# A change to a kernel

A Trainium2 kernel in raw Bass. Each change is traced through the code before it is run; then its result is given, and at the end why.

## The inputs

From the reference program:

~~~python
D_MODEL = 1024
BATCH = 1
SEQ = 512
DEPTH = 2
N_MIXERS = 2
N_META = 16
EXPAND = 2
E_POOL = EXPAND * D_MODEL
POOL_WINDOWS = (2, 4, 8, 16)
N_POOL_GROUPS = len(POOL_WINDOWS)
POOL_GROUP_DIM = E_POOL // N_POOL_GROUPS
E_HGRN = EXPAND * D_MODEL
HGRN_HEAD_DIM = 128
N_HGRN_HEADS = E_HGRN // HGRN_HEAD_DIM
CHUNK = 64
PAD_FRONT = (-N_META) % CHUNK
N_POOL_LAYERS = (DEPTH + 1) // 2
N_HGRN_LAYERS = DEPTH // 2
EPS = 1e-6
N_Q_HEADS = 8
N_KV_HEADS = 2
HEAD_DIM = 64
ATTN_WIDTH = N_Q_HEADS * HEAD_DIM
KV_WIDTH = N_KV_HEADS * HEAD_DIM
WINDOW = 128
ATTN_BLOCK = 128
GMLP_GROUPS = 4
GMLP_GROUP_DIM = 128
GMLP_WIDTH = GMLP_GROUPS * GMLP_GROUP_DIM
CHUNK_2 = 128
SPLITS = (ATTN_WIDTH, KV_WIDTH, KV_WIDTH, ATTN_WIDTH,
          GMLP_WIDTH, GMLP_WIDTH, GMLP_WIDTH, D_MODEL, D_MODEL)
IN_WIDTH = sum(SPLITS)
ALPHA = (2 * DEPTH) ** 0.25
BETA = (8 * DEPTH) ** -0.25
LN_EPS = 1e-5
_drawn_inputs = setup_inputs
def setup_inputs(seed=0):
    out = dict(first_inputs(seed))
    for name, value in second_inputs(seed + 1).items():
        if name != "x":
            out[name + "_2"] = value
    return out
def setup_inputs(seed=0):
    import zlib
    import numpy as np
    out = dict(_drawn_inputs(seed))
    spreads = {}
    factors = {'b_in_2': 8.0,
     'attn_sinks_2': 200.0,
     'gmlp_ln_g_2': 53.878,
     'gmlp_ln_b_2': 50.789,
     'w_spatial_2': 3.029,
     'b_spatial_2': 53.983,
     'b_out_2': 2.807,
     'w_branch_attn_2': 4.01}
    for name, (base, spread) in spreads.items():
        noise = np.random.default_rng([zlib.crc32(name.encode()), seed]).standard_normal(out[name].shape)
        drawn = base * np.exp(spread * noise) if base else spread * noise
        out[name] = __import__('jax').numpy.asarray(drawn.astype(out[name].dtype))
    for name, factor in factors.items():
        out[name] = (out[name] * factor).astype(out[name].dtype)
    return out
~~~

## The kernel

This version passes the check below. Parts that the changes do not touch are left out, as marked.

~~~python
from contextlib import ExitStack
import concourse.bass as bass
from concourse import mybir
F32 = mybir.dt.float32
F32R = mybir.dt.float32r
I32 = mybir.dt.int32
ALU = mybir.AluOpType
ACT = mybir.ActivationFunctionType
AX_X = mybir.AxisListType.X
P = 128
D = 1024
KT = D // P
META = 16
SEQ = 512
T = META + SEQ
# ... lines 16 to 20 left out
CH = SEQ // P
LEVELS = 7
MASKED = 5
# ... lines 24 to 27 left out
HD = 64
ATT_SCALE = HD ** -0.5
# ... lines 30 to 77 left out
PB, UB = PA + A_ITERS * A_PIECES, UA + A_ITERS * A_UNITS
B_PIECES, B_STEPS = 20, 24
PC, UC = PB + NG * B_PIECES, UB + NG * B_STEPS
U7, P7 = UB + 8 + 24 * (NG - 2) + 16, PB + 8 + 20 * (NG - 2) + 16
PO2, PO3 = P7 + 8, P7 + 12
LC = U7 + 8 + 8
AC = (U7 + 8) // 2 + 1
def program(nc, a, out):
    with ExitStack() as ctx:
        def sb(name, shape, dt=F32, where=ctx):
            return where.enter_context(nc.sbuf_tensor(name, shape, dt))
        def sem(name):
            return ctx.enter_context(nc.semaphore(name))
        acc = [ctx.enter_context(nc.psum_tensor(f"acc{s}", [P, 2, 512], F32)) for s in range(2)]
        aux = ctx.enter_context(nc.psum_tensor("aux", [P, 2, 512], F32))
        aux2 = ctx.enter_context(nc.psum_tensor("aux2", [P, 2, 512], F32))
        with ExitStack() as before_h:
            h = sb("h", [P, KT, T], where=before_h)
# ... lines 96 to 102 stand in the diff
        xlo = sb("xlo", [P, KT, T], F32R)
        raw = [sb(f"raw{s}", [P, 2048]) for s in range(RAW)]
        whi = [sb(f"whi{s}", [P, 1024], F32R) for s in range(PIECES)]
        wlo = [sb(f"wlo{s}", [P, 1024], F32R) for s in range(PIECES)]
        ident = sb("ident", [P, P])
        vec1 = sb("vec1", [P, N_V1])
        vec2 = sb("vec2", [P, N_V2])
        ones_d = sb("ones_d", [P, P])
        sqs = sb("sqs", [P, 2, T])
        sq = [sqs[:, s, :] for s in range(2)]
        rstd = sb("rstd", [P, T])
        xns = sb("xns", [P, 2, T])
        xn = [xns[:, s, :] for s in range(2)]
        lb = sb("lb", [P, NH])
        oml = sb("oml", [P, NH])
        qbias = sb("qbias", [P, DEPTH * 4])
        with ExitStack() as in_a:
            xt = sb("xt", [P, CH, D], where=in_a)
            mt = sb("mt", [META, D], where=in_a)
# ... lines 122 to 124 left out
            vpad = [sb(f"vpad{s}", [P, META + T], where=in_a) for s in range(2)]
            spad = [sb(f"spad{s}", [P, META + T], where=in_a) for s in range(2)]
# ... lines 127 to 135 left out
        with ExitStack() as in_b:
            fb, kb, qb, ib, gb = [], [], [], [], []
            for p in range(2):
                for bufs, name, w in ((fb, "fb", T), (kb, "kb", T), (qb, "qb", SEQ), (ib, "ib", T),
                                      (gb, "gb", SEQ)):
                    bufs.append([sb(f"{name}{p}{x}", [P, w], where=in_b) for x in range(2)])
            tb = [{m: sb(f"tb{m}_{x}", [P, T // m if m <= META else SEQ // m], where=in_b)
# ... lines 143 to 151 left out
            vtm = [sb(f"vtm{x}", [META, P], where=in_b) for x in range(2)]
            kt = [sb(f"kt{x}", [P, CH - 1, P], where=in_b) for x in range(2)]
            ktm = [sb(f"ktm{x}", [META, P], where=in_b) for x in range(2)]
# ... lines 155 to 160 left out
            masks = sb("masks", [P, P + 64 * MASKED], I32, where=in_b)
# ... lines 162 to 179 left out
        with ExitStack() as made_from:
            qc = sb("qc", [P, 4, SEQ], where=made_from)
# ... lines 182 to 208 left out
        hi_ready, lo_ready, lin_done = sem("hi_ready"), sem("lo_ready"), sem("lin_done")
# ... lines 210 to 213 left out
        vec_full, vec_ready = sem("vec_full"), sem("vec_ready")
        lb_step, lb_exp = sem("lb_step"), sem("lb_exp")
        sq_ready, sq_used, ms_ready = sem("sq_ready"), sem("sq_used"), sem("ms_ready")
        rstd_ready, xn_ready = sem("rstd_ready"), sem("xn_ready")
        xhi_ready, xlo_ready = sem("xhi_ready"), sem("xlo_ready")
        win_step = sem("win_step")
        uhi_ready, ulo_ready = sem("uhi_ready"), sem("ulo_ready")
        siga_ready, ga_ready = sem("siga_ready"), sem("ga_ready")
        zahi_ready, zalo_ready = sem("zahi_ready"), sem("zalo_ready")
        a_zero = sem("a_zero")
        sgb_ready, f_ready, k_ready = sem("sgb_ready"), sem("f_ready"), sem("k_ready")
        snb_ready, qg_ready = sem("snb_ready"), sem("qg_ready")
        vt_full, vt_ready = sem("vt_full"), sem("vt_ready")
        sc_full, sc_done, q_step, k_step = sem("sc_full"), sem("sc_done"), sem("q_step"), sem("k_step")
        kt_full, kt_ready = sem("kt_full"), sem("kt_ready")
        kv_full, st_ready = sem("kv_full"), sem("st_ready")
        o_full, o2_ready, on_ready = sem("o_full"), sem("o2_ready"), sem("on_ready")
        ot_turned, hm_ready, hr_ready = sem("ot_turned"), sem("hm_ready"), sem("hr_ready")
# ... lines 232 to 238 stand in the diff
        apt_full, apt_ready, ao_full = sem("apt_full"), sem("apt_ready"), sem("ao_full")
        ya_ready, yahi_ready, yalo_ready = sem("ya_ready"), sem("yahi_ready"), sem("yalo_ready")
        vgb_ready, vgg_ready, vgn, vgr_ready = (sem("vgb_ready"), sem("vgg_ready"), sem("vgn"),
                                                sem("vgr_ready"))
        mix_full, yg_step = sem("mix_full"), sem("yg_step")
        yghi_ready, yglo_ready = sem("yghi_ready"), sem("yglo_ready")
        m_ready, mhi_ready, mlo_ready = sem("m_ready"), sem("mhi_ready"), sem("mlo_ready")
        ht_full, bo_full, fnw_landed = sem("ht_full"), sem("bo_full"), sem("fnw_landed")
        hrow_ready = sem("hrow_ready")
        brow_landed, res_ready = sem("brow_landed"), sem("res_ready")
        y0_full, y1_full, y0_even, y1_ready = sem("y0_full"), sem("y1_full"), sem("y0_even"), sem("y1_ready")
        ss_ready, ln_ready, std_ready = sem("ss_ready"), sem("ln_ready"), sem("std_ready")
        bn_ready, mu_ready, xg_ready = sem("bn_ready"), sem("mu_ready"), sem("xg_ready")
        x_ready, xt_full, xthi_ready, xtlo_ready = (sem("x_ready"), sem("xt_full"), sem("xthi_ready"),
                                                    sem("xtlo_ready"))
        gb_landed, out_sent = sem("gb_landed"), sem("out_sent")
        passed = {"sp": sem("passed_sp"), "pool": sem("passed_pool"), "dve": sem("passed_dve")}
        def wait_apart(eng, name, *waits):
# ... lines 257 to 267 left out
        def split_hi(act, kind, m, landed, freed):
            act.wait_ge(raw_landed[(m // 2) % RAW], landed)
            if freed is not None:
                act.wait_ge(lin_done, freed)
# ... lines 272 to 280 left out
        def unit(pe, slot, kind, m, half, K, rhs, tokens, k_wait=None, mid=None):
            hi, lo = piece(whi, kind, m), piece(wlo, kind, m)
            cols = slice(128 * half, 128 * half + 128)
            parts = [(0, 0 if rhs is of_xc else META, SEQ)] if tokens == SEQ else [(0, 0, TH), (1, TH, TH)]
            for n, (bank, t0, w) in enumerate(parts):
                for k in range(K):
                    if n == 0 and k_wait is not None:
                        k_wait(k)
                    mm = products(pe, acc[slot][:, bank, 0:w], (hi[:, k, cols], lo[:, k, cols]),
                                  rhs(k, t0, w), k == 0, k == K - 1)
# ... lines 291 to 294 left out
            mm.then_inc(lin_done, 1)
        def of_x(k, t0, w):
            return xhi[:, k, t0:t0 + w], xlo[:, k, t0:t0 + w]
# ... lines 298 to 308 left out
        def square(act, v, k, t0):
            if k >= 2:
                act.wait_ge(sq_used, 8 * v + k - 1)
            act.activation(sq[k % 2][:, 0:T - t0], h[:, k, t0:T], ACT.Square).then_inc(sq_ready, 1)
# ... lines 313 to 315 left out
        def weighted_inverse(dve, v):
            dve.wait_ge(sq_used, 8 * v + 8)
            inverse_vector(dve, v, aux[:, :, 0:TH], halves(rstd[:, :]), EPS, T)
        def norm_tensor(pe, v, tokens, tiles=range(KT)):
            parts = [(1, 0, SEQ)] if tokens == SEQ else [(0, 0, TH), (1, TH, TH)]
            for k in tiles:
                pe.wait_ge(sq_ready, 8 * v + k + 1)
                for bank, t0, w in parts:
                    mm = pe.matmul(aux[:, bank, 0:w], ones_d[:, :], sq[k % 2][:, t0:t0 + w],
# ... lines 325 to 327 left out
            dve.tensor_scalar(dst, src, eps, None, ALU.add).then_inc(ms_ready, 1)
            dve.wait_ge(ms_ready, 2 * v + 1)
            dve.reciprocal(rstd[:, 0:tokens], rstd[:, 0:tokens]).then_inc(ms_ready, 1)
            dve.wait_ge(rstd_ready, v + 1)
        def x_wait(pe, v):
            return lambda k: pe.wait_ge(xlo_ready, 8 * v + k + 1)
        def q_after(pair, level, x):
            return pair * 2 * (LEVELS + 1) + 2 * level + x + 1
        def k_after(pair, level, x, blocks=False):
            return pair * 4 * LEVELS + 4 * (level - 1) + 2 * x + (2 if blocks else 1)
        def at_level(x, par, m):
            whole = fb[par][x] if m == 1 else tb[x][m]
            n_meta = META // m if m <= META else 0
            n_all = n_meta + SEQ // m
            seq = whole[:, n_meta:n_all].rearrange("p (b two) -> p b two", two=2)
            both = whole[:, 0:n_all].rearrange("p (b two) -> p b two", two=2) if m < META else seq
            return both, seq
        def second_halves(ap, m):
            return ap.rearrange("p (b two m) -> p b two m", two=2, m=m)[:, :, 1, :]
# ... lines 347 to 353 stand in the diff
            m = 2 ** (level - 1)
            cols = masks[:, P + 64 * (level - 1):P + 64 * level].rearrange("p (b m) -> p b m", m=m)
            return cols[:, None, :, :].to_broadcast([P, CH, 64 // m, m])
        STEPS = 6 + LEVELS
        STEP_AT = {s + (1 if s < LEVELS + 5 else 2): s for s in range(STEPS)}
        def b_tensor_step(pe, s, pair, par, z=None):
            for x in range(2):
                big, small = aux2[:, x, :], aux[:, x, :]
                if s == 0:
                    pe.wait_ge(on_ready, 1 + 2 * pair)
                    pe.wait_ge(zb_ready, 1 + 2 * pair)
                    for c in range(CH):
                        pe.transpose(big[:, P * c:P * c + P],
                                     ib[par][x][:, META + P * c:META + P * c + P], ident[:, :])
                    pe.transpose(small[0:META, 0:P], ib[par][x][:, 0:META], ident[:, :]).then_inc(vt_full, 1)
                elif s <= LEVELS + 1:
                    level = s - 1
                    if level == 0:
                        pe.wait_ge(k_ready, 1 + 2 * pair + x + 1)
                        pe.wait_ge(qg_ready, 2 + 4 * pair + x + 1)
                        pe.wait_ge(vt_ready, 4 * pair + 2 * x + 2)
                    else:
                        pe.wait_ge(q_step, q_after(pair, level - 1, x))
                        if level > 1:
# ... lines 378 to 387 stand in the diff
                        keys = kb[par][x][:, META + P * c + 32 * n:META + P * c + 32 * n + 32]
                        q = qb[par][x][:, P * c + 32 * n:P * c + 32 * n + 32]
                        if level == 0:
                            dst = small[rows, P * c + 32 * n:P * c + 32 * n + 32]
                        else:
                            q = second_halves(q, m)
                            dst = small[rows, 64 * c + 16 * n:64 * c + 16 * n + 16]
                            dst = dst.rearrange("p (b m) -> p b m", m=m)
                        mm = pe.matmul(dst, keys, q, start=True, stop=True)
                    mm.then_inc(sc_full, 1)
                elif s == LEVELS + 2:
                    pe.wait_ge(k_step, k_after(pair, LEVELS, x))
                    pe.wait_ge(sc_done, 16 * pair + 14 + x + 1)
                    for c in range(CH - 1):
                        pe.transpose(big[:, P * c:P * c + P],
                                     kb[par][x][:, META + P * c:META + P * c + P], ident[:, :])
                    pe.transpose(big[0:META, 3 * P:4 * P], kb[par][x][:, 0:META], ident[:, :])\
                      .then_inc(kt_full, 1)
                elif s == LEVELS + 3:
                    pe.wait_ge(kt_ready, 4 * pair + 2 * x + 2)
                    pe.wait_ge(sc_done, 16 * pair + 14 + x + 1)
                    pe.matmul(small[:, 0:P], ktm[x][:, :], vtm[x][:, :], start=True, stop=True)
                    for c in range(CH - 1):
                        mm = pe.matmul(small[:, P * (c + 1):P * (c + 2)], kt[x][:, c, :], vt[x][:, c, :],
                                       start=True, stop=True)
                    mm.then_inc(kv_full, 1)
                elif s == LEVELS + 4:
                    pe.wait_ge(st_ready, 8 * pair + 4 * x + 4)
                    pe.wait_ge(q_step, q_after(pair, LEVELS, x))
                    for c in range(CH):
                        pe.matmul(big[:, P * c:P * c + P], ab[x][:, c, :], vt[x][:, c, :], start=True,
                                  stop=False)
                        mm = pe.matmul(big[:, P * c:P * c + P], qb[par][x][:, P * c:P * c + P],
                                       st[x][:, c, :], start=False, stop=True)
                    mm.then_inc(o_full, 1)
                else:
                    pe.wait_ge(on_ready, 1 + 2 * pair + x + 1)
                    for c in range(CH):
                        mm = pe.transpose(small[:, P * c:P * c + P], xn[x][:, P * c:P * c + P], ident[:, :])
                    mm.then_inc(ot_turned, 1)
        def b_vector_step(dve, s, pair, par, z=(zhib, zlob)):
            if 1 <= s <= LEVELS + 1:
                level = s - 1
                for x in range(2):
                    dve.wait_ge(sc_full, 16 * pair + 2 * level + x + 1)
                    q = qb[par][x][:, :]
                    if level == 0:
                        dve.tensor_tensor(q, q, fb[par][x][:, META:T], ALU.mult).then_inc(q_step, 1)
                        dve.copy_predicated(ab[x][:, :, :], mask_of(0),
                                            aux[:, x, :].rearrange("p (c t) -> p c t", c=CH))\
                           .then_inc(sc_done, 1)
                        continue
                    dve.wait_ge(sc_done, 16 * pair + 2 * (level - 1) + x + 1)
                    dve.wait_ge(q_step, q_after(pair, level - 1, x))
                    if level > 1:
                        dve.wait_ge(k_step, k_after(pair, level - 1, x, True))
                    m = 2 ** (level - 1)
                    nb = 64 // m
                    blocks = at_level(x, par, m)[1][:, :, 0]
# ... lines 447 to 449 left out
                    if level > MASKED:
                        for n in range(64 // m):
                            rows = slice(2 * m * n, 2 * m * n + m)
                            done = dve.tensor_copy(ab[x][rows, :, 2 * m * n + m:2 * m * (n + 1)],
                                                   aux[rows, x, 0:m * CH].rearrange("p (c t) -> p c t", c=CH))
# ... lines 455 to 457 left out
                    dve.copy_predicated(dst, mask_of(level),
                                        aux[:, x, 0:256].rearrange("p (c b m) -> p c b m", c=CH, m=m))\
                       .then_inc(sc_done, 1)
            elif s == LEVELS + 3:
                for x in range(2):
# ... lines 463 to 465 left out
                    dve.tensor_copy(st[x][:, 0, :], aux[:, x, 0:P]).then_inc(st_ready, 1)
                    for c in range(CH - 1):
                        dve.wait_ge(st_ready, 8 * pair + 4 * x + c + 1)
                        dve.scalar_tensor_tensor(out=st[x][:, c + 1, :], in0=st[x][:, c, :],
                                                 scalar=tb[x][128][:, c:c + 1],
                                                 in1=aux[:, x, P * (c + 1):P * (c + 2)],
# ... lines 472 to 478 left out
            elif s == LEVELS + 5:
                for x in range(2):
                    dve.wait_ge(ot_turned, 2 * pair + x + 1)
                    dve.wait_ge(qg_ready, 2 + 4 * pair + 2 + x + 1)
                    dve.scalar_tensor_tensor(out=og[x][:, :], in0=aux[:, x, :],
                                             scalar=vec1[:, bass.ds(ONW + 2 * pair + x, 1)],
                                             in1=gb[par][x][:, :], op0=ALU.mult, op1=ALU.mult)\
                       .then_inc(zb_ready, 1)
                for x in range(2):
                    dve.wait_ge(zbhi_ready, 2 * pair + x + 1)
                    at = 2 * par + x
                    dve.tensor_tensor(z[1][:, at, :], og[x][:, :], z[0][:, at, :], ALU.subtract)\
                       .then_inc(zblo_ready, 1)
        def b_scalar_step(act, s, pair, par, z=(zhib, zlob)):
            if s == 0:
                for x in range(2):
# ... lines 495 to 497 left out
                    act.activation(vtm[x][:, :], aux[0:META, x, 0:P], ACT.Copy).then_inc(vt_ready, 1)
            elif s == LEVELS + 2:
                for x in range(2):
# ... lines 501 to 503 left out
                    act.activation(ktm[x][:, :], aux2[0:META, x, 3 * P:4 * P], ACT.Copy).then_inc(kt_ready, 1)
# ... lines 505 to 520 left out
            elif s == LEVELS + 5:
                for x in range(2):
                    act.wait_ge(zb_ready, 1 + 2 * pair + x + 1)
                    act.activation(z[0][:, 2 * par + x, :], og[x][:, :], ACT.Copy).then_inc(zbhi_ready, 1)
# ... lines 525 to 537 left out
        def c_base(i):
            return LC + C_STEPS * i
# ... lines 540 to 583 left out
        def freed_c(M):
            i, m = divmod(M - PIECES, C_PIECES)
            return c_base(i) + FREED[m] if M >= PIECES else c_base(0) - PIECES + M + 1
        def of_xc(k, t0, w):
            return xch[:, k, t0:t0 + w], xcl[:, k, t0:t0 + w]
# ... lines 589 to 684 left out
        def _(pool):
            pool.memset(ones_d[:, :], 1.0 / D).then_inc(ones_ready, 1)
            for buf in vpad + spad:
                pool.memset(buf[:, 0:META], 0.0).then_inc(pads_ready, 1)
# ... lines 689 to 691 left out
            with pool.Fori(0, NG) as i:
                for par in range(2):
                    pair = 2 * i + par
                    for level in range(1, LEVELS + 1):
                        for x in range(2):
                            pool.wait_ge(sc_full, 16 * pair + 2 * level + x + 1)
                            if level > 1:
                                pool.wait_ge(k_step, k_after(pair, level - 1, x, True))
                            m = 2 ** (level - 1)
                            both = at_level(x, par, m)[0]
                            n = both.shape[1]
                            k = kb[par][x][:, 0 if m < META else META:T]
                            pool.tensor_tensor(first_halves(k, m), first_halves(k, m),
                                               both[:, :, 1].unsqueeze(2).to_broadcast([P, n, m]), ALU.mult)\
                                .then_inc(k_step, 1)
                            pool.tensor_tensor(tb[x][2 * m][:, 0:n], both[:, :, 0], both[:, :, 1], ALU.mult)\
                                .then_inc(k_step, 1)
            pool.wait_ge(x_ready, 4)
# ... lines 710 to 720 stand in the diff
                        c = m - GA_PIECES
                        v = vn[:, c, :]
                        pool.wait_ge(vgn, 14 * i + 11 + c)
                        pool.tensor_tensor(v, v, gvg[:, :], ALU.mult).then_inc(vn_step, 1)
                        pool.wait_ge(vn_step, 8 * i + 2 * c + 1)
                        pool.tensor_tensor(v, v, bevg[:, :], ALU.add).then_inc(vn_step, 1)
        @block.tensor
        def _(pe):
            pe.wait_ge(const_landed, 16 * 8)
            pe.transpose(aux2[:, 0, 0:N_V1], rows1[:, :], ident[0:N_V1, 0:N_V1]).then_inc(vec_full, 1)
            pe.transpose(aux2[:, 1, 0:N_V2], rows2[:, :], ident[0:N_V2, 0:N_V2]).then_inc(vec_full, 1)
            pe.wait_ge(x_landed, 16 * (CH + 1))
            for k in range(KT):
                pe.wait_ge(acc_done[k % 2], k // 2)
                for c in range(CH):
                    pe.transpose(acc[k % 2][:, 0, P * c:P * c + P], xt[:, c, P * k:P * k + P], ident[:, :])
                pe.transpose(acc[k % 2][:, 1, 0:META], mt[:, P * k:P * k + P], ident[0:META, 0:META])\
                  .then_inc(lin_done, 1)
# ... lines 739 to 743 left out
            with pe.Fori(0, A_ITERS) as i:
                for u, (gg, stage, n, kind, m, half) in enumerate(A_PLAN):
# ... lines 746 to 748 left out
                    if stage == "grp":
                        rhs = lambda k, t0, w: (uhi[:, k, t0:t0 + w], ulo[:, k, t0:t0 + w])
                        k_wait = (lambda k: pe.wait_ge(ulo_ready, 4 * G + k + 1)) if n == 0 else None
                    elif stage == "out":
                        rhs = lambda k, t0, w: (zhia[:, k, t0:t0 + w], zloa[:, k, t0:t0 + w])
# ... lines 754 to 773 left out
            def b_out(g, u0h, p0):
                z = lambda k, t0, w: (zhib[:, k, :], zlob[:, k, :])
# ... lines 776 to 789 left out
            def g2_part(c, j):
# ... lines 791 to 793 left out
                for n in range(4):
                    pe.matmul(dst[:, P * n:P * n + P], h[:, 4 * j + n, META + P * c:META + P * c + P],
                              ident[:, :], start=(n == 0), stop=False, is_transpose=True)
                for k in range(GT):
# ... lines 798 to 802 left out
                    hi, lo = piece(whi, "vg", m), piece(wlo, "vg", m)
                    mm = products(pe, dst, (zhib[:, k, P * c:P * c + P], zlob[:, k, P * c:P * c + P]),
                                  (hi[:, k % 2, :], lo[:, k % 2, :]), False, k == GT - 1 and c >= 2)
                    if c == 1 and k % 2 == 1:
                        mm.then_inc(lin_done, 1)
                if c >= 2 and j == 1:
                    mm.then_inc(ht_full, 1)
            def g3_part(dst, c, j, tiles, first, last):
                for k in tiles:
# ... lines 812 to 815 left out
                    hi, lo = piece(whi, "vg", m), piece(wlo, "vg", m)
                    mm = products(pe, dst[:, j, :], (zh[:, P * c:P * c + P], zl[:, P * c:P * c + P]),
                                  (hi[:, k % 2, :], lo[:, k % 2, :]), first and k == tiles[0],
                                  last and k == tiles[-1])
                    if c == CH - 1 and k % 2 == 1:
                        mm.then_inc(lin_done, 1)
# ... lines 822 to 830 left out
            def turn(b, c):
                pe.wait_ge(x_ready, 4 * b + c + 1)
                pe.wait_ge(xtlo_ready, 4 * b + c)
                dst = aux2 if b else aux
                for k in range(KT):
                    mm = pe.transpose(dst[:, k // 4, P * (k % 4):P * (k % 4) + P],
                                      xr[:, c, P * k:P * k + P], ident[:, :])
                mm.then_inc(xt_full, 1)
            for j in range(2):
                g3_part(aux2, 2, j, (0, 1), True, False)
            for c in range(3):
                for j in range(2):
                    mm = g3_part(aux2 if c == 2 else acc[c], c, j, (2, 3), False, True)
                mm.then_inc(bo_full, 1)
            turn(0, 0)
            pe.wait_ge(hrow_ready, 1)
            for j in range(2):
                g3_part(aux2, 3, j, (0, 1, 2, 3), True, True)
                if j == 0:
                    turn(0, 1)
            def att_tensor(i, s):
                base = 16 * i
                if s < len(ATT):
# ... lines 854 to 866 stand in the diff
                    pe.wait_ge(apt_ready, 1 + base + s - 1)
                    for x in range(2):
                        for kb_ in range(0 if b else 1, 2):
                            mm = pe.transpose(aux2[:, 0, P * (2 * x + kb_):P * (2 * x + kb_ + 1)],
                                              pr[(s - 1) % 2][:, x, P * kb_:P * kb_ + P], ident[:, :])
                    mm.then_inc(apt_full, 1)
                if 2 <= s:
                    p, b = ATT[s - 2]
# ... lines 875 to 883 stand in the diff
                                           start=(kb_ == (0 if b else 1)), stop=(kb_ == 1))
                    mm.then_inc(ao_full, 1)
            def side_tensor(i, what, n):
                if what == "vtc":
                    pe.wait_ge(acc_done[1], c_done(i, 5))
                    for c in range(CH):
                        mm = pe.transpose(aux2[:, 0, P * c:P * c + P], vf[:, P * c:P * c + P], ident[:, :])
                    mm.then_inc(vtc_full, 1)
                elif what == "ws":
                    pe.wait_ge(lc_landed, 96 * i + 96)
                    for g in range(4):
                        mm = pe.transpose(aux2[:, 1, P * g:P * g + P], ws[:, g, :], ident[:, :])
                    mm.then_inc(ws_full, 1)
                elif what == "att":
                    if n == 0:
                        pe.wait_ge(vtc_ready, i + 1)
                    att_tensor(i, n)
                else:
                    pe.wait_ge(vn_step, 8 * i + 8)
                    pe.wait_ge(yg_step, 1 + 12 * i + max(3 * n - 2, 0))
                    for c in range(CH):
                        mm = pe.matmul(aux[:, 1, P * c:P * c + P], vn[:, c, P * n:P * n + P], wst[:, n, :],
                                       start=True, stop=True)
                    mm.then_inc(mix_full, 1)
            def q_part(i, u, half):
                M = C_PIECES * i + u
                hi, lo = piece(whi, "k8", M), piece(wlo, "k8", M)
# ... lines 911 to 915 left out
                t0 = 2 * P * half
                for k in range(KT):
                    mm = products(pe, acc[u % 2][:, u // 2, t0:t0 + 2 * P], (hi[:, k, :], lo[:, k, :]),
                                  of_xc(k, t0, 2 * P), k == 0, k == KT - 1)
                if half:
                    mm.then_inc(lin_done, 1)
            def wo_first(i):
                for s in range(2):
                    pe.wait_ge(acc_done[s], c_done(i, WO_UNIT + s) - 1)
                for q in range(4):
                    M = C_PIECES * i + WO_PIECE + q
                    hi, lo = piece(whi, "vg", M), piece(wlo, "vg", M)
                    pe.wait_ge(lo_ready, PC + M + 1 + CREDIT)
                    for c in range(CH):
                        for kk in range(2):
# ... lines 931 to 933 left out
                            mm = products(pe, acc[c // 2][:, c % 2, :],
                                          (mhi[:, k, P * c:P * c + P], mlo[:, k, P * c:P * c + P]),
                                          (hi[:, kk, :], lo[:, kk, :]), k == 0, k == KT - 1)
                        if q == 3 and c < CH - 1:
                            mm.then_inc(y0_full, 1)
                    mm.then_inc(lin_done, 1)
            def wo_second(i, c):
                if c >= 2:
                    pe.wait_ge(y1_ready, 4 * i + c - 1)
                for k in range(KT):
                    M = C_PIECES * i + WO_PIECE + 4 + k // 2
                    hi, lo = piece(whi, "vg", M), piece(wlo, "vg", M)
                    if c == 0 and k % 2 == 0:
                        pe.wait_ge(lo_ready, PC + M + 1 + CREDIT)
                    mm = products(pe, aux[:, c % 2, :],
                                  (mhi[:, k, P * c:P * c + P], mlo[:, k, P * c:P * c + P]),
                                  (hi[:, k % 2, :], lo[:, k % 2, :]), k == 0, k == KT - 1)
                    if c == CH - 1 and k % 2 == 1:
                        mm.then_inc(lin_done, 1)
# ... lines 953 to 956 left out
            for i in range(DEPTH):
# ... lines 958 to 962 left out
                for (stage, index, kind, m, half, u), q, side in C_ORDER:
                    if stage == "q":
                        continue
                    M = C_PIECES * i + m
# ... lines 967 to 969 left out
                    if stage == "vg":
                        if q == 0:
                            pe.wait_ge(acc_done[1], c_done(i, u + 1) - 1)
                        hi, lo = piece(whi, kind, M + q), piece(wlo, kind, M + q)
                        for c in range(CH):
                            for kk in range(2):
                                k = 2 * q + kk
                                mm = products(pe, acc[c // 2][:, c % 2, :], of_xc(k, P * c, P),
                                              (hi[:, kk, :], lo[:, kk, :]), k == 0, k == KT - 1)
                        mm.then_inc(lin_done, 1)
                    else:
                        k_wait = None
                        if stage in ("bra", "brg"):
                            y, ready = ((yah, yal), yalo_ready) if stage == "bra" else ((ygh, ygl), yglo_ready)
                            rhs = lambda k, t0, w: (y[0][:, k, :], y[1][:, k, :])
# ... lines 985 to 995 left out
        def _(act):
# ... lines 997 to 1020 left out
            with act.Fori(0, A_ITERS) as i:
                for u, (gg, stage, n, kind, m, half) in enumerate(A_PLAN):
                    G, slot = 2 * i + gg, u % 2
                    if stage != "out":
                        act.wait_ge(lin_done, UA + A_UNITS * i + u + 1)
# ... lines 1026 to 1045 left out
            def b_pair(i, part, process, after):
                pair, u0, p0 = pair_units(i, part)
                par = int(part in ("odd", "last"))
# ... lines 1049 to 1054 left out
                for j, (what, x) in enumerate(PAIR_UNITS):
# ... lines 1056 to 1065 left out
                    elif what == "q":
                        act.wait_ge(f_ready, 2 * pair + x + 1)
                        act.activation(sgb[x][:, 0:SEQ], qb[par][x][:, :], ACT.Sigmoid).then_inc(sgb_ready, 1)
                    elif what == "g":
                        act.wait_ge(qg_ready, 2 + 4 * pair + x + 1)
                        act.activation(sgb[x][:, 0:SEQ], gb[par][x][:, :], ACT.Sigmoid).then_inc(sgb_ready, 1)
                    m = j + AHEAD
                    b_split(p0, m, "k8" if m < 8 else after, u0 + m - 3)
            def b_out_splits(u0, p0, ahead):
                for n in range(1, OUT_UNITS, 2):
                    m = n // 2 + AHEAD
                    if m < 4 or ahead:
                        act.wait_ge(lin_done, u0 + n + 1)
# ... lines 1079 to 1102 left out
            def turned_hi(b, c):
                act.wait_ge(xt_full, 4 * b + c + 1)
                src = aux2 if b else aux
# ... lines 1106 to 1134 left out
            def att_scalar(i, s):
                base = 16 * i
                if s < len(ATT):
                    p, b = ATT[s]
                    lo, z = (0 if b else P), s % 2
                    act.wait_ge(arow, 4 * (base + s) + 4)
                    for x in range(2):
                        act.activation(pr[z][:, x, lo:], sc[z][:, x, lo:], ACT.Exp,
# ... lines 1143 to 1157 left out
            for i in range(DEPTH):
                def bias(col):
                    return vec2[:, NIN2 * i + col:NIN2 * i + col + 1]
                act.wait_ge(lin_done, c_base(i))
# ... lines 1162 to 1170 left out
                rows(bevg[:, :], row("gmlp_ln_b_2", 512))
                rows(bsp[:, :, :].rearrange("p g t -> p (g t)"),
                     a["b_spatial_2"].rearrange("l g t -> l (g t)")[i:i + 1, :].to_broadcast([P, 512]))
                rows(sinks[:, :], row("attn_sinks_2", 8))
                for (stage, index, kind, m, half, u), q, side in C_ORDER:
                    slot, n = u % 2, index % 4
                    psum = acc[slot][:, u // 2 if stage == "q" else 0, :]
                    b = bias(COL2[stage] + index) if stage in COL2 else None
                    step = STEP_OF[stage, index] - (3 - q if stage == "vg" else 0)
                    if stage not in ("bra", "brg"):
                        act.wait_ge(lin_done, c_base(i) + step)
                    if stage == "q":
                        act.activation(qc[:, n, :], psum, ACT.Identity, scale=ATT_SCALE,
                                       bias=qbias[:, 4 * i + n:4 * i + n + 1]).then_inc(acc_done[slot], 1)
                    elif stage in ("k", "v"):
                        act.activation((kf if stage == "k" else vf)[:, :], psum, ACT.Identity, bias=b)\
                           .then_inc(acc_done[slot], 1)
                        if stage == "k":
# ... lines 1189 to 1195 stand in the diff
                    elif stage == "u":
                        act.activation(ug[:, n, :], psum, ACT.Gelu, bias=b).then_inc(acc_done[slot], 1)
                    elif stage in ("ga", "gg"):
                        if index == 4:
                            act.wait_ge(mlo_ready, 8 * i + 4)
                        act.activation((gac if stage == "ga" else ggc)[:, n, :], psum, ACT.Sigmoid, bias=b)\
                           .then_inc(acc_done[slot], 1)
                    for what, s in side:
                        if what == "att":
                            att_scalar(i, s)
                    for what, s in side:
                        if what == "att":
                            att_scalar_turned(i, s)
                        elif what == "vtc":
                            act.wait_ge(vtc_full, i + 1)
                            act.activation(vtc[:, :, :], aux2[:, 0, :].rearrange("p (c d) -> p c d", c=CH),
                                           ACT.Copy).then_inc(vtc_ready, 1)
                        elif what == "mix":
# ... lines 1214 to 1228 left out
                    M = m + q + AHEAD
# ... lines 1230 to 1235 left out
                if i < DEPTH - 1:
                    M = C_PIECES * (i + 1)
# ... lines 1238 to 1253 left out
        def _(dve):
# ... lines 1255 to 1284 left out
            for k in range(KT):
                dve.wait_ge(lin_done, k + 1)
                dve.tensor_copy(h[:, k, META:T], acc[k % 2][:, 0, :])
                dve.tensor_copy(h[:, k, 0:META], acc[k % 2][:, 1, 0:META]).then_inc(acc_done[k % 2], 1)
# ... lines 1289 to 1302 left out
            with dve.Fori(0, A_ITERS) as i:
                for u, (gg, stage, n, kind, m, half) in enumerate(A_PLAN):
                    G, slot = 2 * i + gg, u % 2
                    done = UA // 2 + (A_UNITS // 2) * i + u // 2 + 1
                    if stage != "out":
                        dve.wait_ge(lin_done, UA + A_UNITS * i + u + 1)
                    if stage == "v":
# ... lines 1310 to 1313 left out
                        dve.tensor_tensor(halves(v[:, META:META + T]), acc_all(slot), halves(rstd[:, :]),
# ... lines 1315 to 1318 left out
                        def shifted(buf, by):
                            return buf[:, META - by:META - by + T]
# ... lines 1321 to 1331 left out
                        dve.tensor_tensor(spad[1][:, META:2 * META], spad[1][:, META:2 * META],
# ... lines 1333 to 1355 left out
                    else:
                        dve.wait_ge(lin_done, UA + A_UNITS * i + u + 1)
# ... lines 1358 to 1370 left out
            dve.memset(aux[:, :, :], 0.0)
            def b_pair(i, part, process, after):
                pair, u0, p0 = pair_units(i, part)
                par = int(part in ("odd", "last"))
# ... lines 1375 to 1380 left out
                def finish(j):
                    what, x = PAIR_UNITS[j]
                    col = bass.ds(2 * pair + x, 1)
                    if what == "f":
                        dve.wait_ge(sgb_ready, 6 * pair + x + 1)
                        dve.tensor_scalar(fb[par][x][:, :], sgb[x][:, :], oml[:, col], lb[:, col],
                                          ALU.mult, ALU.add).then_inc(f_ready, 1)
                        dve.wait_ge(snb_ready, 2 * pair + x + 1)
                        dve.tensor_scalar(kb[par][x][:, :], snb[x][:, :], oml[:, col], None, ALU.mult)\
                           .then_inc(k_ready, 1)
                    elif what in "qg":
                        dve.wait_ge(sgb_ready, 6 * pair + (3 if what == "q" else 5) + x)
                        dst = (qb if what == "q" else gb)[par][x]
                        dve.tensor_tensor(dst[:, :], dst[:, :], sgb[x][:, 0:SEQ], ALU.mult)\
                           .then_inc(qg_ready, 1)
                for j, (what, x) in enumerate(PAIR_UNITS):
                    side()
                    dve.wait_ge(lin_done, u0 + j + 1)
                    if what in "fi":
                        dst = (snb if what == "f" else ib[par])[x]
# ... lines 1401 to 1404 left out
                    else:
                        dst = (qb if what == "q" else gb)[par][x]
                        dve.tensor_tensor(dst[:, :], acc[x][:, 0, :], rstd[:, META:T], ALU.mult)\
# ... lines 1408 to 1418 left out
            def b_out(u0, p0, ahead):
                for n in range(OUT_UNITS):
                    dve.wait_ge(lin_done, u0 + n + 1)
                    dve.tensor_tensor(h[:, n, META:T], acc[n % 2][:, 0, :], h[:, n, META:T], ALU.add)\
# ... lines 1423 to 1444 left out
            def turned_lo(b, c):
                dve.wait_ge(xthi_ready, 4 * b + c + 1)
                src = aux2 if b else aux
# ... lines 1448 to 1450 left out
            def h_row(c):
# ... lines 1452 to 1454 left out
                else:
                    dve.wait_ge(lin_done, LC)
# ... lines 1457 to 1488 left out
            def y_first(i, c):
                if c < CH - 1:
                    dve.wait_ge(y0_full, 3 * i + c + 1)
                else:
                    dve.wait_ge(lin_done, c_base(i) + WO_LIN + 4)
# ... lines 1494 to 1500 left out
            def y_second(i, c):
                if c < CH - 1:
                    dve.wait_ge(y1_full, 3 * i + c + 1)
                else:
                    dve.wait_ge(lin_done, c_base(i + 1))
                row = xr[:, c, 512:1024]
                dve.tensor_tensor(row, aux[:, c % 2, :], row, ALU.add).then_inc(y1_ready, 1)
# ... lines 1508 to 1513 left out
                if c == 0:
                    dve.wait_ge(gb_landed, 32 * i + 32)
                dve.scalar_tensor_tensor(out=xr[:, c, :], in0=xr[:, c, :], scalar=lnst[:, c, 12:13], in1=lng,
                                         op0=ALU.subtract, op1=ALU.mult).then_inc(xg_ready, 1)
                dve.wait_ge(xg_ready, 4 * i + c + 1)
                dve.wait_ge(std_ready, 4 * i + 4 + c + 1)
                dve.scalar_tensor_tensor(out=xr[:, c, :], in0=xr[:, c, :], scalar=lnst[:, c, 15:16], in1=lnb,
                                         op0=ALU.mult, op1=ALU.add).then_inc(x_ready, 1)
            def residual(i, c):
                if c == 0:
                    dve.wait_ge(brow_landed, 16 * i + 16)
                dve.scalar_tensor_tensor(out=xr[:, c, :], in0=xr[:, c, :], scalar=ALPHA, in1=brow,
                                         op0=ALU.mult, op1=ALU.add).then_inc(res_ready, 1)
            def att_vector(i, s):
                base = 16 * i
                if s < len(ATT):
                    p, b = ATT[s]
                    lo, z = (0 if b else P), s % 2
                    dve.wait_ge(asc_full, base + s + 1)
                    for x in range(2):
                        dve.scalar_tensor_tensor(out=sc[z][:, x, lo:], in0=nd[:, lo:], scalar=SLOPES[2 * p + x],
                                                 in1=aux[:, 0, 2 * P * x + lo:2 * P * (x + 1)],
                                                 op0=ALU.mult, op1=ALU.add).then_inc(asc_ready, 1)
                    dve.wait_ge(asc_ready, 1 + 2 * (base + s) + 2)
                    dve.tensor_reduce(sm[z][:, 0, :], sc[z][:, :, lo:], AX_X, ALU.max).then_inc(arow, 1)
                    dve.wait_ge(arow, 4 * (base + s) + 1)
                    sink = sinks[:, 2 * p:2 * p + 2]
                    dve.tensor_tensor(sm[z][:, 1, :], sm[z][:, 0, :], sink, ALU.max).then_inc(arow, 1)
                    dve.wait_ge(arow, 4 * (base + s) + 2)
                    dve.tensor_scalar(sm[z][:, 2, :], sm[z][:, 1, :], -1.0, None, ALU.mult).then_inc(arow, 1)
                    dve.tensor_tensor(sm[z][:, 3, :], sink, sm[z][:, 1, :], ALU.subtract).then_inc(arow, 1)
            def att_vector_norm(i, s):
                base = 16 * i
                if s < len(ATT):
                    p, b = ATT[s]
                    lo, z = (0 if b else P), s % 2
                    dve.wait_ge(aexp, 3 * (base + s) + 3)
                    dve.tensor_tensor(sm[z][:, 6, :], sm[z][:, 4, :], sm[z][:, 5, :], ALU.add).then_inc(aprob, 1)
                    dve.wait_ge(aprob, 4 * (base + s) + 1)
                    dve.reciprocal(sm[z][:, 7, :], sm[z][:, 6, :]).then_inc(aprob, 1)
                    dve.wait_ge(aprob, 4 * (base + s) + 2)
                    for x in range(2):
                        dve.tensor_scalar(pr[z][:, x, lo:], pr[z][:, x, lo:], sm[z][:, 7, x:x + 1], None,
                                          ALU.mult).then_inc(aprob, 1)
# ... lines 1558 to 1565 left out
            def mix_vector(i, g):
                y, w0 = xn[g % 2][:, 0:SEQ], 12 * i + 3 * g
                dve.wait_ge(mix_full, 4 * i + g + 1)
                dve.tensor_tensor(y.rearrange("p (c t) -> p c t", c=CH),
                                  aux[:, 1, :].rearrange("p (c t) -> p c t", c=CH),
# ... lines 1571 to 1595 left out
            def c_split(M):
                kind = C_KIND[M % C_PIECES]
                dve.wait_ge(raw_landed[(M // 2) % RAW], 4 * PC + 16 * (M // 4 + 1))
                dve.wait_ge(lin_done, freed_c(M))
                dve.tensor_copy(piece(whi, kind, M), raw_view(kind, M)).then_inc(hi_ready, 1)
            for i in range(DEPTH):
                for (stage, index, kind, m, half, u), q, side in C_ORDER:
                    slot, n = u % 2, index % 4
                    psum = acc[slot][:, 0, :]
                    step = c_base(i) + STEP_OF[stage, index]
# ... lines 1606 to 1611 left out
                    elif stage == "vg" and q == 3:
                        dve.wait_ge(lin_done, step)
# ... lines 1614 to 1617 left out
                    elif stage == "bra":
                        dve.wait_ge(lin_done, step)
                        dve.tensor_tensor(gac[:, n, :], psum, gac[:, n, :], ALU.mult).then_inc(acc_done[slot], 1)
                    elif stage == "brg":
                        dve.wait_ge(lin_done, step)
# ... lines 1623 to 1632 left out
                    M = m + q + AHEAD
# ... lines 1634 to 1658 left out
                M = C_PIECES * i
# ... lines 1660 to 1686 left out
def shape_constants(np):
# ... lines 1688 to 1694 left out
    for level in range(MASKED):
        m = 2 ** level
# ... lines 1697 to 1718 left out
~~~

## The check

Each version is built for the chip and then run in the instruction-level simulator with its race detector on. The run must end, and the outputs must be finite and agree with the reference within bounds. A version can fail by a data race, a semaphore race, a deadlock, NaN or inf, wrong values, a read of memory that it has not written, or a refusal by the build. The simulator fills memory that was never written with NaN and refuses most reads of bytes that still belong to an earlier tile.

## Change 1, to the kernel above

~~~diff
--- before.py
+++ after.py
@@ -96,7 +96,7 @@
         with ExitStack() as in_h:
             mhi = sb("mhi", [P, KT, SEQ], F32R, where=in_h)
         with ExitStack() as in_h:
-            kc = [sb(f"kc{n}", [P, 2, SEQ], where=in_h) for n in range(2)]
+            kc = [sb(f"kc{n}", [P, SEQ], where=in_h) for n in range(2)]
             vn = sb("vn", [P, CH, 512], where=in_h)
         sb("h_room", [P, KT, T])
         xhi = sb("xhi", [P, KT, T], F32R)
@@ -232,7 +232,7 @@
         zb_ready, zbhi_ready, zblo_ready = sem("zb_ready"), sem("zbhi_ready"), sem("zblo_ready")
         lc_landed, ws_full, ws_ready = sem("lc_landed"), sem("ws_full"), sem("ws_ready")
         sigc_ready, kd_landed = sem("sigc_ready"), sem("kd_landed")
-        kz_ready, vn_step = sem("kz_ready"), sem("vn_step")
+        vn_step = sem("vn_step")
         vtc_full, vtc_ready = sem("vtc_full"), sem("vtc_ready")
         asc_full, asc_ready, arow = sem("asc_full"), sem("asc_ready"), sem("arow")
         aexp, aprob = sem("aexp"), sem("aprob")
@@ -347,7 +347,8 @@
         def first_halves(ap, m):
             return ap.rearrange("p (b two m) -> p b two m", two=2, m=m)[:, :, 0, :]
         def unmasked(level):
-            return [(c, n) for c in range(CH) for n in range(64 >> (level - 1))] if level > MASKED else []
+            return [(c, n, r) for c in range(CH) for n in range(64 >> (level - 1))
+                    for r in range(0, 2 ** (level - 1), 32)] if level > MASKED else []
         def mask_of(level):
             if level == 0:
                 return masks[:, None, 0:P].to_broadcast([P, CH, P])
@@ -378,10 +379,10 @@
                             pe.wait_ge(k_step, k_after(pair, level - 1, x))
                         pe.wait_ge(sc_done, 16 * pair + 2 * (level - 1) + x + 1)
                     m = 2 ** (level - 1) if level else None
-                    for c, n in unmasked(level):
-                        s0, t0 = P * c + 2 * m * n, P * c + 2 * m * n + m
-                        mm = pe.matmul(small[2 * m * n:2 * m * n + m, m * c:m * c + m],
-                                       kb[par][x][:, META + s0:META + s0 + m], qb[par][x][:, t0:t0 + m],
+                    for c, n, r in unmasked(level):
+                        s0, t0 = P * c + 2 * m * n + r, P * c + 2 * m * n + m
+                        mm = pe.matmul(small[2 * m * n + r:2 * m * n + r + 32, m * c:m * c + m],
+                                       kb[par][x][:, META + s0:META + s0 + 32], qb[par][x][:, t0:t0 + m],
                                        start=True, stop=True)
                     for c, n in [(c, n) for c in range(CH) for n in range(4)] if level <= MASKED else []:
                         rows = slice(32 * n, 32 * n + 32)
@@ -710,11 +711,6 @@
             pool.dma_start(nd[:, :], a["c_nd"]).then_inc(c_landed, 16)
             pool.dma_start(causal[:, :], a["c_causal"]).then_inc(c_landed, 16)
             for i in range(DEPTH):
-                pool.wait_ge(lin_done, c_base(i))
-                for kv in range(2):
-                    for x in range(2):
-                        pool.memset(kc[kv][HD * x:HD * x + HD, 1 - x, :], 0.0).then_inc(kz_ready, 1)
-                pool.wait_ge(kz_ready, 4 * i + 4)
                 for m in range(PIECES, WO_PIECE):
                     split_lo(pool, C_KIND[m], C_PIECES * i + m, PC)
                     if GA_PIECES <= m < GA_PIECES + CH:
@@ -854,13 +850,14 @@
                     p, b = ATT[s]
                     if s == 0:
                         pe.wait_ge(kd_landed, 64 * i + 64)
-                        pe.wait_ge(kz_ready, 4 * i + 4)
                         pe.wait_ge(ws_ready, i + 1)
                     pe.wait_ge(asc_ready, 1 + 2 * (base + s))
                     lo = 0 if b else P
-                    pe.matmul(aux[:, 0, :].rearrange("p (x k) -> p x k", x=2)[:, :, lo:],
-                              qc[:, p, P * b:P * b + P], kc[p // 2][:, :, P * (b - 1) + lo:P * (b + 1)],
-                              start=True, stop=True).then_inc(asc_full, 1)
+                    for x in range(2):
+                        d = slice(HD * x, HD * x + HD)
+                        mm = pe.matmul(aux[:, 0, 2 * P * x + lo:2 * P * (x + 1)], qc[d, p, P * b:P * b + P],
+                                       kc[p // 2][d, P * (b - 1) + lo:P * (b + 1)], start=True, stop=True)
+                    mm.then_inc(asc_full, 1)
                 if 1 <= s <= len(ATT):
                     b = ATT[s - 1][1]
                     pe.wait_ge(aprob, 4 * (base + s - 1) + 4)
@@ -875,9 +872,9 @@
                     pe.wait_ge(apt_ready, 1 + base + s - 1)
                     if b == 0:
                         pe.wait_ge(ya_ready, 1 + 4 * i + p)
-                    for x in range(2):
-                        kv = (2 * p + x) // 4
-                        for kb_ in range(0 if b else 1, 2):
+                    for kb_ in range(0 if b else 1, 2):
+                        for x in range(2):
+                            kv = (2 * p + x) // 4
                             mm = pe.matmul(aux2[HD * x:HD * x + HD, 1, P * b:P * b + P],
                                            vtc[:, b - 1 + kb_, HD * kv:HD * kv + HD],
                                            pt[(s - 2) % 2][:, 2 * x + kb_, :],
@@ -1189,7 +1186,7 @@
                             act.wait_ge(acc_done[slot], c_done(i, u))
                             for kv in range(2):
                                 for x in range(2):
-                                    act.dma_start(kc[kv][HD * x:HD * x + HD, x, :],
+                                    act.dma_start(kc[kv][HD * x:HD * x + HD, :],
                                                   kf[HD * kv:HD * kv + HD, :]).then_inc(kd_landed, 16)
                     elif stage in ("za", "zg"):
                         act.activation(sgc[slot][:, :], psum, ACT.Sigmoid, bias=b).then_inc(sigc_ready, 1)
~~~

### Trace

1. Hunks in order.
 - `kc`: from `[P, 2, SEQ]` to `[P, SEQ]` per kv, 4 KiB to 2 KiB. `vn` after it in the same stack moves down, over the reused `h`/`mhi` bytes.
 - Semaphore `kz_ready` is dropped.
 - `unmasked(level)` yields triples `(c, n, r)`, with `r` stepping by 32.
 - The score matmuls of levels above `MASKED` become 32-row outputs in `small` (a bank of `aux`).
 - Pool loses `wait_ge(lin_done, c_base(i))`, four memsets of `kc` and the wait on `kz_ready`.
 - `att_tensor` scores: one 128-row matmul into `aux` bank 0 becomes two 64-row matmuls; the PE wait on `kz_ready` goes.
 - Attention output into `aux2` bank 1: loop order `x`, `kb_` becomes `kb_`, `x`.
 - The ACT DMAs into `kc` lose an index.

2. `kc` and `vn` placement. `mhi` is 8 * 512 * 4 = 16 KiB. Formerly `kc` took 8 KiB and `vn` 8 KiB; now they take 4 and 8, so `vn` lies on `mhi` tiles 2 to 5 instead of 4 to 7. Can an `mhi` write of the first half now hit a live `vn`? `brg` uses `rhs` from `ygh, ygl`, and its contraction runs over the gated mix outputs, so its product follows the mix matmuls `pe.matmul(aux[:, 1, ...], vn[:, c, P * n:P * n + P], ...)` that read `vn`. The merged tile needs `brg`, so those reads are over before its split on the printed dependency chain. The lines that write `mhi` are left out.

3. The other direction: layer 1 writes `kc` and `vn` while layer 0's `wo_second` reads `mhi`? The DMA into `kc` follows `act.wait_ge(acc_done[slot], c_done(i, u))`, and that ACT evacuation follows `act.wait_ge(lin_done, c_base(i) + step)`. For i = 1 this lies beyond `c_base(1)`, the count that closes `wo_second(0, 3)`; TensorE matmuls complete in program order. For i = 0 the count lies past `LC`, after the printed transposes of `h`. The removed Pool wait is not needed for this.

4. `kz_ready`. The printed uses were the Pool increment, the Pool wait and the PE wait; all three go. No printed wait on it remains, so no engine waits for a lost increment.

5. Who writes the new `kc`? `act.dma_start(kc[kv][HD * x:HD * x + HD, :], kf[HD * kv:HD * kv + HD, :])` runs for kv 0, 1 and x 0, 1: four DMAs cover partitions 0 to 63 and 64 to 127 of both buffers, all 512 columns. Each adds 16, so a layer adds 64, and PE keeps `pe.wait_ge(kd_landed, 64 * i + 64)`. No byte is read unwritten, and the zeros have no reader left.

6. Removed Pool wait, other effects. Pool may now reach `split_lo(pool, C_KIND[m], C_PIECES * i + m, PC)` of layer 1 earlier. The hi part is held by `dve.wait_ge(lin_done, freed_c(M))`; for M = C_PIECES + PIECES this is `c_base(1) + FREED[PIECES]`, past the dropped count. The body of `split_lo` is left out, so whether it waits for that hi part cannot be shown. The `vn` arithmetic keeps `pool.wait_ge(vgn, 14 * i + 11 + c)`.

7. `unmasked`. Level 6: m = 32, n in 0, 1, r = 0 only. Outputs are rows 0:32 and 64:96, columns 32c to 32c + 32, identical to before. Level 7: m = 64, n = 0, r in 0, 32. Last trip c = 3, r = 32: rows 32:64, columns 192:256, keys `META + 416` to `META + 448`, queries 448 to 512. Keys 384 to 447 are covered by the two r trips. The VectorE reader takes `rows = slice(2 * m * n, 2 * m * n + m)`, or 0:64, and columns `0:m * CH`, or 0:256, all written.

8. Legality of those matmuls: output starts 0, 32 and 64 are column tile positions, and the contraction uses all 128 partitions of `kb` and `qb`, hence one row tile. Different column tiles may use one bank concurrently. Every matmul has `start=True, stop=True`, so no partial sum can lose its bits. `mm.then_inc(sc_full, 1)` sits on the last one, which completes last.

9. Attention output loop. For b = 1: kb_ = 0 with x = 0, x = 1, then kb_ = 1 with x = 0, x = 1. Two groups are open at once in `aux2` bank 1. Does the second `start` clear the first? x = 0 writes partitions 0:64 (quadrants 0, 1), x = 1 writes 64:128 (quadrants 2, 3). The Trainium skill (PSUM page) makes the cleared region bank by written quadrants, and calls groups in different quadrants independent. For b = 0 only kb_ = 1 runs, with start and stop both true. The operands `vtc` and `pt` span 128 partitions, so these are column tiles of full row height. The sums survive.

10. New score matmuls, values. First trip s with p = 0, b = 0: lo = 128. x = 0 writes `aux[:, 0, 128:256]` from `qc[0:64, 0, 0:128]` and `kc[0][0:64, 0:128]`; x = 1 writes `aux[:, 0, 384:512]` from partitions 64:128. A middle case p = 2, b = 1: lo = 0, `kc[1]`, columns 0:256 and 256:512. Last block p = 3, b = 3: keys 256 to 512, within `SEQ`. VectorE reads `2 * P * x + lo:2 * P * (x + 1)`, exactly the written columns. Head 2p + x sits at partitions 64x of `qc`, and `kc[p // 2]` holds its kv head in both halves. The arithmetic is right.

11. The same two matmuls as array tiles. x = 0 contracts over partitions 0:64 and x = 1 over 64:128, so they occupy different row groups. Both give 128 output partitions, so both cover every quadrant of `aux` bank 0. Is anything between them? The loop body holds only `d = slice(...)` and `mm = pe.matmul(...)`; `mm.then_inc(asc_full, 1)` comes after the loop, and no wait separates x = 0 from x = 1.

12. Does issue order close that? The Trainium skill (TensorE page) says matmuls in distinct row groups run concurrently, starting about 4 ns apart, and complete in order. Ordered completion does not keep their writes apart in time. The PSUM page says different row tiles cannot access the same bank at once, that software must separate them, and that two such writes in one bank and quadrant raise a collision at four or more fp32 columns. Here each has 128 or 256 columns. Disjoint columns do not help, because the rule is by bank and quadrant. Before the change one 128-row matmul wrote both halves, with zeros in `kc` isolating the heads, so no row tiles met. The suspicion stands.

13. How early: it occurs at the first attention step of layer 0, s = 0, and again at every step up to `len(ATT)`. It needs no unusual schedule, since the two matmuls are adjacent on one queue. The wait `pe.wait_ge(asc_ready, 1 + 2 * (base + s))` protects against the VectorE reader of the earlier step, not x = 1 against x = 0 of the same step.

14. Weighing. Placement, zero removal, 32-row pieces, quadrant groups and semaphore counts show no fault in the printed lines. The unordered pair of row-tile writes into `aux` bank 0 is the one conflict found, on every attention step. The forecast is a PSUM bank conflict reported as a data race; the remaining doubt is whether the detector models concurrent row tiles, since the computed values would otherwise agree.

Verdict before the run: it fails with a data race (chance of passing: 32 in 100).

### Result

The version failed with a data race.

~~~text
PsumBankConflict: PSUM bank conflict (core 0): PE WRITE(aux) and the earlier PE WRITE(aux) both use PSUM bank 4, partitions 0-31, and nothing orders them: the earlier instruction is PE instruction #8003 and engine PE is only synchronized with PE instructions through #7978. PSUM collision: two Tensor Engine matmuls from different row tiles (stationary operands at SBUF partitions 0 and 64, tiling mode 64x128) write the same PSUM bank quadrant (partitions 0-127 and 0-127) without ordering. The PE array runs different row tiles of one tiling mode concurrently; on trn2 this is NRT error 1004 (PSUM_COLLISION) at 4 or more fp32 columns per matmul and silently wrong sums at 1-2 columns.
Prior Instruction I-7658 :  PE Matmult wait:S[asc_ready]>=1 out=[dt.float32@aux_set+128:[[1024, 128], [1, 128]]] in=[dt.float32@kc0_set:[[512, 64], [1, 128]], dt.float32@qc_set:[[2048, 64], [1, 128]]] start_tensor_calc=True stop_tensor_calc=True tile_size=(64, 128) tile_position=(0, 0) 
Current Instruction I-7659 :  PE Matmult out=[dt.float32@aux_set+384:[[1024, 128], [1, 128]]] in=[dt.float32@kc0_set+32768:[[512, 64], [1, 128]], dt.float32@qc_set+131072:[[2048, 64], [1, 128]]] start_tensor_calc=True stop_tensor_calc=True tile_size=(64, 128) tile_position=(64, 0)  update:S[asc_full]++1
~~~

## Trying a fix

Steps 11 and 12 found this. I-7658 is x = 0 (tile position (0, 0), `aux` from column 128) and I-7659 is x = 1 (position (64, 0), column 384), at s = 0. A completion wait must separate them; `asc_full` can keep its count.

~~~diff
--- before.py
+++ after.py
@@ -233,5 +233,5 @@
         lc_landed, ws_full, ws_ready = sem("lc_landed"), sem("ws_full"), sem("ws_ready")
         sigc_ready, kd_landed = sem("sigc_ready"), sem("kd_landed")
-        vn_step = sem("vn_step")
+        asc_half, vn_step = sem("asc_half"), sem("vn_step")
         vtc_full, vtc_ready = sem("vtc_full"), sem("vtc_ready")
         asc_full, asc_ready, arow = sem("asc_full"), sem("asc_ready"), sem("arow")
@@ -858,5 +858,7 @@
                         mm = pe.matmul(aux[:, 0, 2 * P * x + lo:2 * P * (x + 1)], qc[d, p, P * b:P * b + P],
                                        kc[p // 2][d, P * (b - 1) + lo:P * (b + 1)], start=True, stop=True)
-                    mm.then_inc(asc_full, 1)
+                        mm.then_inc(asc_full if x else asc_half, 1)
+                        if x == 0:
+                            pe.wait_ge(asc_half, base + s + 1)
                 if 1 <= s <= len(ATT):
                     b = ATT[s - 1][1]
~~~

The x = 1 matmul now issues only after x = 0 has completed. `asc_half` rises once per step, as `asc_full` does, so `base + s + 1` fits both layers, and the next increment follows the wait on the same engine. `asc_ready` already separates steps. The new semaphore takes the place of `kz_ready`. The remaining risk is a hidden fault from the moved `vn` or the dropped Pool wait, in lines left out. Chance of passing: 88 in 100.

The patched version passed the check.

The run confirms the ordering wait, with the rest of change 1 kept; no chip ran the patched version. The patch cures the fault: x = 1 issues after x = 0 has completed. It gives up the overlap of the two row tiles, which writes to one bank and quadrant cannot have. The moved `vn` and the dropped Pool wait passed only together with the rest; neither was tested alone.

## Why change 1 failed

The rule comes from the message and from the Trainium skill's PSUM page: different row tiles may not write one PSUM bank at the same time, and software must keep them apart. Before the change the single 128-row matmul, with zeros in `kc` keeping the heads apart, left no second row tile to meet. By the PSUM page a chip would be harmed too, with error 1004 at four or more fp32 columns; no chip was run here.

The trace in hindsight. The forecast before the first run was right; steps 11 and 12 decide the case and hold.

Step 6 is false where it says "this is `c_base(1) + FREED[PIECES]`": for M = C_PIECES + PIECES, `divmod(M - PIECES, C_PIECES)` gives (1, 0), so the index is `FREED[0]`. The values of `FREED` are left out, so "past the dropped count" was not shown there either.

Step 2 rests on unprinted writers of `mhi`, and step 6 on the unprinted body of `split_lo`; the patched version passed with both the moved `vn` and the dropped wait in place. The first result settles step 14's doubt: the checker does model concurrent row tiles.

To carry over. When one full-height matmul is split into matmuls whose operands start at different SBUF partitions, check that their outputs do not share a PSUM bank and quadrant, or that something orders the writes; disjoint columns and one engine queue are not enough.
